# A change to a kernel

A Trainium2 kernel in Tile. Each change is traced through the code before it is run; then its result is given, and at the end why.

## The inputs

From the reference program:

~~~python
D_MODEL = 1024
BATCH = 1
SEQ = 256
DEPTH = 1
DEC_BATCH = 1
DEC_SEQ = 256
PAST_LEN = 128
N_META = 16
SSM_HEADS = 16
SSM_HEAD_DIM = 64
D_SSM = SSM_HEADS * SSM_HEAD_DIM
SSM_GROUPS = 2
HEADS_PER_GROUP = SSM_HEADS // SSM_GROUPS
D_STATE = 128
D_CONV = 5
D_CONV_CH = D_SSM + 2 * SSM_GROUPS * D_STATE
CHUNK = 128
META_PAD = CHUNK - N_META
MLA_HEADS = 8
QK_NOPE_DIM = 64
QK_ROPE_DIM = 32
V_HEAD_DIM = 64
Q_LORA_RANK = 384
KV_LORA_RANK = 256
D_ATTN = MLA_HEADS * V_HEAD_DIM
ROPE_THETA = 10000.0
Q_BLOCK = 128
D_MIX = D_SSM + D_ATTN
SPLIT_Z = D_SSM
SPLIT_XBC = SPLIT_Z + D_CONV_CH
SPLIT_DT = SPLIT_XBC + 2 * SSM_HEADS
SPLIT_CQ = SPLIT_DT + Q_LORA_RANK
SPLIT_CKV = SPLIT_CQ + KV_LORA_RANK
D_IN_PROJ = SPLIT_CKV + QK_ROPE_DIM
PEER_HEADS = 8
N_KEYS = 128
N_EXPERTS = N_KEYS * N_KEYS
PEER_TOPK = 16
D_KEY = 256
D_SUBKEY = D_KEY // 2
PEER_BLOCK = 256
DEEPNORM_ALPHA = (2.0 * DEPTH) ** 0.25
DEEPNORM_BETA = (8.0 * DEPTH) ** -0.25
EPS = 1e-5
~~~

The reference program's inputs, by name, type and shape:

~~~text
x_prompt: float32 [1, 256, 1024]
x_sample: float32 [1, 256, 1024]
meta_tokens: float32 [16, 1024]
ln_in_g: float32 [1024]
ln_in_b: float32 [1024]
w_in: float32 [1, 1024, 3264]
conv_w: float32 [1, 5, 1536]
conv_b: float32 [1, 1536]
dt_bias_fwd: float32 [1, 16]
dt_bias_bwd: float32 [1, 16]
a_log_fwd: float32 [1, 16]
a_log_bwd: float32 [1, 16]
d_skip: float32 [1, 16]
ssm_norm_g: float32 [1, 1024]
q_norm_g: float32 [1, 384]
w_uq: float32 [1, 384, 768]
kv_norm_g: float32 [1, 256]
w_ukv: float32 [1, 256, 1024]
attn_norm_g: float32 [1, 512]
w_out: float32 [1, 1536, 1024]
ln1_g: float32 [1, 1024]
ln1_b: float32 [1, 1024]
peer_w_query: float32 [1, 1024, 2048]
peer_sub_keys: float32 [1, 2, 8, 128, 128]
peer_u: float32 [1, 16384, 1024]
peer_v: float32 [1, 16384, 1024]
ln2_g: float32 [1, 1024]
ln2_b: float32 [1, 1024]
~~~

## The kernel

This version passes the check below. Parts that the changes do not touch are left out, as marked.

~~~python
import itertools
import math
from contextlib import ExitStack
import concourse.bass as bass
import concourse.tile as tile
from concourse import mybir
F32 = mybir.dt.float32
F32R = mybir.dt.float32r
I32 = mybir.dt.int32
F16 = mybir.dt.float16
U32 = mybir.dt.uint32
AF = mybir.ActivationFunctionType
OP = mybir.AluOpType
AX = mybir.AxisListType
PSUM = bass.MemoryType.PSUM
D = 1024
NM = 16
L = 272
T = 256
HS = 16
HA = 8
KEYS = 128
EPS = 1e-5
ALPHA = 2.0 ** 0.25
NCAND = 80
BIG = -3.0e38
GT = 0
ND = 384
GSC = 2.0 ** 14
GBB = 2
RES = 2
SPILL = 8
SP0 = 1
UPR = 2
RAWS = 3
GROWS = 5
NL = 4
VB, WHB = 2, 4
WARM, WARM_LN = 2, 2
GS = 0
TC = {"schedule_with_timeline_sim": True}
GDOWN, GUP, GLATE = 1.0, 2.0, 1.25
FIN = 116
EROWS, MRATE = 4, 0.8
HP = 400
RM, RS2, RM3, RS3, Q0 = 0.6, 0.6, 1.0, 0.7, 13
BANKS = (((3, 4, 5, 6), (), (0, 1, 2), (), (7,)), ((3, 4, 5), (6, 7), (0, 1, 2), (), (0, 1, 2)),
         ((3, 4, 5), (6, 7), (), (0, 1), (2,)), ((3, 4, 5), (6, 7), (0, 1), (), (2,)),
         ((3, 4), (6, 7), (2, 5), (0, 1), ()), ((3, 4, 5), (6, 7), (0, 1, 2), (), ()))
DEL = (3, 2)
SSA, SSM, SSX, SSY = "pd", "p", "p", "p"
WBUF = (3, 2)
ARAW = 3
# ... lines 54 to 56 left out
TILES = ((0, 16), (16, 128), (144, 128))
def build(ctx, tc, i, o):
    nc = tc.nc
    const = ctx.enter_context(tc.tile_pool(name="const", bufs=1))
    small = ctx.enter_context(tc.tile_pool(name="small", bufs=2))
    dram = ctx.enter_context(tc.tile_pool(name="dram", bufs=1, space=bass.MemoryType.DRAM))
    blk = ctx.enter_context(tc.tile_pool(name="blk", bufs=1))
    def pool(name, bufs, side="left", space=None):
        kw = {"space": space} if space is not None else {"side": side}
        return tc.tile_pool(name=name, bufs=bufs, reuse_waits="tile", **kw)
    def bcast_row(ap, n):
        return bass.AP(tensor=ap.tensor, offset=ap.offset, ap=[[0, 128], [1, n]])
    def cload(name, shape, src, eng=None):
        t = const.tile(shape, F32, name=name)
        (eng or nc.sync).dma_start(t, src)
        return t
# ... lines 73 to 75 left out
    sst = ExitStack()
    wst = ctx.enter_context(pool("wst", 1, "right"))
# ... lines 78 to 91 left out
    def ln_load(t):
        x = lnp.tile([128, D], F32, name="xin")
        nc.sync.dma_start(x, i[f"x{t // 2}"][(t % 2) * 128:(t % 2 + 1) * 128])
        return x
    eps = const.tile([128, 1], F32, name="eps")
    nc.vector.memset(eps, EPS)
    warm = small.tile([128, 1], F32, name="warm")
    nc.scalar.activation(warm, eps, AF.Sqrt)
    xin0.append(ln_load(0))
    xm = lnp.tile([128, 128], F32, name="xm", bufs=1)
    nc.scalar.dma_start(xm, i["meta"].rearrange("t (s d) -> (t s) d", s=8))
    for n, v in (("g", "ln_in_g"), ("b", "ln_in_b")):
        lnc["m" + n] = lnp.tile([128, 128], F32, name="m" + v, bufs=1)
# ... lines 105 to 108 left out
    for n, v in (("g", "ln_in_g"), ("b", "ln_in_b")):
        lnc[n] = lnp.tile([128, D], F32, name=v, bufs=1)
# ... lines 111 to 117 left out
    rope = ph.tile([128, L], F32, name="rope")
    nc.gpsimd.dma_start(rope, i["rope"])
    ones = const.tile([128, 128], F32, name="ones")
    nc.vector.memset(ones, 1.0)
    hd = [dram.tile([128, D], F32, name=f"hd{t}") for t in range(4)]
    zd = [dram.tile([128, D], F32, name=f"zd{t}") for t in range(4)]
    x1d = [dram.tile([128, D], F32, name=f"x1d{t}") for t in range(4)]
    gd = dram.tile([16, 128, ND // 16, 128], F32, name="gd")
    turn = {}
    def eng(phase, pattern):
        n = turn[phase] = turn.get(phase, -1) + 1
        return {"d": nc.vector, "p": nc.gpsimd}[pattern[n % len(pattern)]]
    def stream(src, n, lo_eng, own=None):
        p, x, nr, nb, W = own or (wst, "w", *WBUF, 1024)
        raw = p.tile([128, W], F32, name=x + "raw", bufs=nr)
        nc.sync.dma_start(raw[:, :n], src)
        hi = p.tile([128, W], F32R, name=x + "hi", bufs=nb)
        lo = p.tile([128, W], F32R, name=x + "lo", bufs=nb)
        nc.scalar.copy(hi[:, :n], raw[:, :n])
        lo_eng.tensor_tensor(lo[:, :n], raw[:, :n], hi[:, :n], op=OP.subtract)
        return hi[:, :n], lo[:, :n]
    raws = itertools.cycle(("wraw", "whi", "wraw", "wlo", "wraw", "whi", "wlo"))
    def whole(src, n, own=None):
        p, x, nr, W = own or (wst, None, None, 1024)
        name = next(raws) if own is None else x
        raw = p.tile([128, W], F32, name=name, bufs=nr or WBUF[name != "wraw"])
        nc.sync.dma_start(raw[:, :n], src)
        return raw[:, :n]
    def mm1(out, parts, n_done=0, n_all=None):
        n_all = n_all or len(parts)
        for n, (a, b) in enumerate(parts, n_done):
            nc.tensor.matmul(out, a, b, start=(n == 0), stop=(n == n_all - 1))
    def mm3(out, parts, n_done=0, n_all=None):
        n_all = n_all or 3 * len(parts)
        n = n_done
        for ah, al, bh, bl in parts:
            for a, b in ((ah, bh), (ah, bl), (al, bh)):
                nc.tensor.matmul(out, a, b, start=(n == 0), stop=(n == n_all - 1))
                n += 1
    def newton(out, w, P, n):
        v, t, y = (w[:P, q, :n] for q in range(3))
        nc.vector.tensor_single_scalar(t.bitcast(I32), v.bitcast(I32), 1, op=OP.logical_shift_right)
        nc.vector.tensor_scalar(y.bitcast(I32), t.bitcast(I32), -1.0, float(0x5F3759DF), op0=OP.mult, op1=OP.add)
        for it in range(3):
            if n == 1:
                nc.vector.scalar_tensor_tensor(t, y, v, y, op0=OP.mult, op1=OP.mult)
            else:
                nc.vector.tensor_tensor(t, y, v, op=OP.mult)
                nc.vector.tensor_tensor(t, t, y, op=OP.mult)
            nc.vector.tensor_scalar(t, t, -0.5, 1.5, op0=OP.mult, op1=OP.add)
            nc.vector.tensor_tensor(out if it == 2 else y, y, t, op=OP.mult)
    def rstd_of(out, ms, P, scale, n=1):
        w = small.tile([128, 3, 2], F32, name="nr")
        nc.vector.tensor_scalar(w[:P, 0, :n], ms, scale, EPS, op0=OP.mult, op1=OP.add)
        newton(out, w, P, n)
    def rstd_act(out, var, P):
        nc.scalar.activation(out, var, AF.Sqrt, bias=eps[:P], scale=1.0)
        nc.vector.reciprocal(out, out)
    def ln_stats(x, act=False):
        st = small.tile([128, 2, 6], F32, name="ln_st")
        mv = small.tile([128, 2], F32, name="ln_mv")
        rs = small.tile([128, 1], F32, name="ln_rs", bufs=4)
        P = 128
# ... lines 181 to 187 left out
        return mv, rs
    def layer_norm(dst, x, P, g, b, stats=None):
        mv, rs = stats or ln_stats(x)
        for c in range(2):
            cl = slice(c * 512, (c + 1) * 512)
            nc.vector.scalar_tensor_tensor(dst[:P, cl], x[:P, cl], mv[:P, 0:1], g[:P, cl], op0=OP.subtract, op1=OP.mult)
            nc.vector.scalar_tensor_tensor(dst[:P, cl], dst[:P, cl], rs[:P], b[:P, cl], op0=OP.mult, op1=OP.add)
    def transpose_split(pt, src, P, k0, dsts):
        for j in range(4):
            nc.tensor.transpose(pt[:, j, :P], src[:P, (k0 + j) * 128:(k0 + j + 1) * 128], ident[:P, :P])
        for hi, lo in dsts:
            nc.scalar.copy(hi, pt[:, :, :P])
            nc.vector.tensor_tensor(lo, pt[:, :, :P], hi, op=OP.subtract)
    def transpose_all(pt, src, k0, dst):
        for j in range(4):
            nc.tensor.transpose(pt[:, j], src[:, (k0 + j) * 128:(k0 + j + 1) * 128], ident)
        nc.scalar.copy(dst, pt)
    def transpose_gain(pt, src, k0, dst, g):
        for j in range(4):
            nc.tensor.transpose(pt[:, j], src[:, (k0 + j) * 128:(k0 + j + 1) * 128], ident)
        nc.vector.tensor_tensor(dst, pt, g.to_broadcast([128, 4, 128]), op=OP.mult)
    def blk_tile(shape):
        return blk.tile(shape, F32, name="blk", bufs=4)
    xbc = [blk_tile([128, 12, L])]
    yn = [blk_tile([128, 12, T])]
    misc = [ph.tile([128, L], F32, name="misc0")]
    pp = ctx.enter_context(pool("pp", 1, space=PSUM))
    def banks(*ns):
        it = itertools.cycle(ns)
        return lambda: pp.tile([128, 512], F32, name=f"bank{next(it)}")
    pu_bank = banks(0, 1)
    sets, held = {}, {}
    def phase(n):
        for k, b in enumerate(BANKS[n]):
            if b != held.get(k):
                held[k] = b
                sets[k] = banks(*b)
    def pm():
        return sets[2]()
    def at():
        return sets[0]()
    def sa():
        return sets[1]()
    def wa():
        return sets[3]()
    def mp():
        return sets[4]()
    phase(0)
    def quad(p):
        return p.rearrange("p (a b) -> p a b", a=4)
    hT = [(q.tile([128, 8, L], F32R, name=f"hT{s}"), blk.tile([128, 8, L], F32R, name="blk", bufs=4))
          for s, q in ((0, pha), (1, phb))]
    cqkv = {}
    def ln_meta():
        st = small.tile([128, 6], F32, name="lm_st")
        mv = small.tile([128, 4], F32, name="lm_mv")
        nc.vector.bn_stats(st, xm)
        nc.vector.bn_aggr(mv[:, 0:2], st)
        pt = at()
# ... lines 247 to 251 left out
        rs = small.tile([128, 1], F32, name="ln_rs", bufs=4)
# ... lines 253 to 255 left out
        pt = at()
        nc.tensor.transpose(pt[:, :128], xm, ident)
        for hi, lo in hT:
# ... lines 259 to 261 left out
    def ln_in(ts):
# ... lines 263 to 271 left out
        for t in ts:
            h = lnp.tile([128, D], F32, name="hln")
# ... lines 274 to 280 left out
    KT = ((0, 96), (96, 96), (192, 80))
    sc = 1.0 / math.sqrt(96.0)
    AOWN = (mw, "araw", ARAW, 512)
    def mla(s):
        for _ in range(DEL[s]):
            yield 1
        cn, rs = cqkv[s]
        dg = mw.tile([96, 96], F32, name="dg", bufs=1)
# ... lines 289 to 292 left out
        Rk = mw.tile([64, L], F32, name="sq", bufs=1)
        nc.scalar.copy(Rk, pR[:64, :L])
        scr = small.tile([128, 2], F32, name="scr")
        nc.vector.tensor_scalar(scr, rs[:, 0:2], sc, None, op0=OP.mult)
        kT = md.tile([128, HA, L], F32, name="kT")
        V = md.tile([96, 3, 512], F32, name="V")
# ... lines 299 to 319 left out
        ob = [mw.tile([128, 512], F32, name="ob") for _ in range(2)]
        for h in range(HA):
# ... lines 322 to 324 left out
            qT = mw.tile([128, T], F32, name="qT")
            nc.scalar.copy(qT[0:64], pq[0:64, :T])
            nc.vector.tensor_tensor(qT[64:128], pq[64:128, :T], rope[64:128, NM:], op=OP.mult)
            for t in range(2):
                ps = at()
                nc.tensor.matmul(ps[:, :L], qT[:, t * 128:(t + 1) * 128], kT[:, h], start=True, stop=True)
                mx = small.tile([128, 2], F32, name="mx")
                nc.vector.tensor_reduce(mx[:, 0:1], ps[:, :L], axis=AX.X, op=OP.max)
                nc.vector.tensor_scalar(mx[:, 0:1], mx[:, 0:1], scr[:, t:t + 1], -1.0, op0=OP.mult, op1=OP.mult)
                Pm = mw.tile([128, 288], F32, name="Pm")
# ... lines 335 to 339 left out
                PT = mw.tile([96, 3, 128], F32, name="PT")
                nc.scalar.copy(PT, p2[:96, :384].rearrange("p (a b) -> p a b", a=3))
                rv = small.tile([128, 1], F32, name="rv")
# ... lines 343 to 348 left out
        r = small.tile([128, 2], F32, name="mlr")
        for t in range(2):
            jk = mw.tile([128, 512], F16, name="sq", bufs=1)
# ... lines 352 to 357 left out
    def gate(s, c):
# ... lines 359 to 362 left out
        for t in range(2):
# ... lines 364 to 366 left out
            th = phw.tile([128, L], F32, name="th", bufs=2)[:, :256]
            nc.scalar.activation(th, pz, AF.Tanh, scale=0.5)
            zt = phw.tile([128, L], F32, name="cv")[:, :256]
# ... lines 370 to 372 left out
    def win(s):
        H, Lo = hT[s]
        for u in (W1 if s else W0):
# ... lines 376 to 381 left out
            if u < 12:
                cv = phw.tile([128, L], F32, name="cv")
# ... lines 384 to 389 left out
                th = phw.tile([128, L], F32, name="th", bufs=2)
# ... lines 391 to 394 left out
            else:
                k = u - 13
                if k == 0:
                    cqkv[s] = ph.tile([128, 5, L], F32, name="cn"), small.tile([128, 5], F32, name="rs")
# ... lines 399 to 402 left out
                sq = phw.tile([128, L], F32, name="sq", bufs=3)
# ... lines 404 to 413 left out
                if k == 4:
                    w = small.tile([128, 3, 5], F32, name="nrq")
# ... lines 416 to 420 left out
    def step(gen, n=1):
        for _ in range(n):
            if next(gen, None) is None:
                return False
        return True
    def mix(main, *others):
        acc = [0.0] * len(others)
        n = 0
        for _ in main:
            for q, (g, rate) in enumerate(others):
                acc[q] += rate
                while acc[q] >= 1.0:
                    acc[q] -= 1.0
                    step(g)
    ss_p = []
    ssp, sse = {}, {}
    def ssd_prep(s):
        pb_ = sa if s else at
        def tmp():
            if s:
                return ss_p[1].tile([128, 512], F32, name="A2", bufs=1)
            return phw.tile([128, L], F32, name="cv")
        dt = sp.tile([128, 3, 32], F32, name="dt")
        dA = sp.tile([128, 3, 32], F32, name="dA")
        nc.gpsimd.memset(dt, 0.0)
        pt = pb_()
# ... lines 447 to 475 left out
        rd = dram.tile([HS, 512], F32, name=f"rd{s}")
# ... lines 477 to 486 left out
        cs = sp.tile([128, 8, 32], F32, name="cs")
        ex = sp.tile([128, 8, 32], F32, name="ex")
# ... lines 489 to 494 left out
        ex0 = sp.tile([NM, 2, 32], F32, name="ex0")
        nc.scalar.activation(ex0, pc0[:NM, :64].rearrange("p (a b) -> p a b", a=2), AF.Exp)
        xw = sp.tile([128, 4, HS], F32, name="xw")
# ... lines 498 to 502 left out
    def ssd(s):
        sd, sw = ss_p
        X = xbc[s]
# ... lines 506 to 508 left out
        yg = [sd.tile([128, D], F32, name=f"y{j}") for j in range(2)]
        ss = small.tile([128, 2, 2], F32, name="ss")
        for g in range(2):
            Bt, Ct = X[:, 8 + g], X[:, 10 + g]
            raw, mf, mb = [], {}, {}
            for j, (c0, P) in enumerate(TILES):
                pb = sa()
                nc.tensor.matmul(pb[:P, :256], Bt[:, c0:c0 + P], Ct[:, NM:], start=True, stop=True)
                r = sw.tile([128, 256], F32, name=f"cb{j}", bufs=1)
                nc.scalar.copy(r[:P], pb[:P, :256])
                raw.append(r)
                if j:
                    dcol = slice((j - 1) * 128, j * 128)
                    mf[j] = sw.tile([128, 128], F32, name=f"mf{j}", bufs=1)
                    mb[j] = sw.tile([128, 128], F32, name=f"mb{j}", bufs=1)
# ... lines 524 to 526 left out
            for j, (c0, P) in enumerate(TILES):
# ... lines 528 to 530 left out
                xx = sw.tile([128, 512], F32, name=f"xt{j}", bufs=1)
# ... lines 532 to 534 left out
            def scaled(j, w):
                P = TILES[j][1]
                t = sw.tile([128, 512], F32, name="xs_s")
                eng("ssx", SSX).tensor_tensor(t[:P].rearrange("p (h d) -> p h d", h=8),
                                        xt[j][:P].rearrange("p (h d) -> p h d", h=8),
                                        w[:P, hs, None].to_broadcast([P, 8, 64]), op=OP.mult)
                return t
            for j in (1, 2):
                dcol = slice((j - 1) * 128, j * 128)
                pd = sa()
                for q in range(2):
                    R = sw.tile([128, 4, 2, 128], F32, name="R", bufs=1)
                    nc.sync.dma_start(R, bass.AP(tensor=rd.tensor,
                                                 offset=rd.offset + (g * 8 + q * 4) * 512 + (j - 1) * 128,
                                                 ap=[[0, 128], [256, 8], [1, 128]]))
                    A = sw.tile([128, 4, 128], F32, name="A")
                    A2 = quad(sw.tile([128, 512], F32, name="A2", bufs=1))
                    Dm = sw.tile([128, 4, 128], F32, name="Dm")
                    for hh in range(4):
                        h = g * 8 + q * 4 + hh
                        cf = cs[:, (j - 1) * 4, h:h + 1]
                        cb = cs[:, (j - 1) * 4 + 1, HS + h:HS + h + 1]
                        nc.scalar.activation(A[:, hh], R[:, hh, 0], AF.Relu, bias=cf, scale=-1.0)
                        nc.vector.tensor_scalar(A2[:, hh], R[:, hh, 1], cb, 0.0, op0=OP.subtract, op1=OP.max)
                        nc.scalar.activation(Dm[:, hh], mf[j], AF.Copy, scale=dt[:, j, h:h + 1])
                        nc.vector.scalar_tensor_tensor(Dm[:, hh], mb[j], dt[:, j, HS + h:HS + h + 1], Dm[:, hh],
                                                       op0=OP.mult, op1=OP.add)
                    eng("ssa", SSA).tensor_tensor(A, A, A2, op=OP.add)
                    nc.scalar.activation(A, A, AF.Exp, scale=-1.0)
                    eng("ssm", SSM).tensor_tensor(A, A, Dm, op=OP.mult)
                    for hh in range(4):
                        sl = slice((q * 4 + hh) * 64, (q * 4 + hh + 1) * 64)
                        nc.tensor.matmul(pd[:, sl], A[:, hh], xt[j][:, sl], start=True, stop=True)
                    yield 1
                pf = sa()
                x0 = scaled(0, xw[:, j - 1])
                nc.tensor.matmul(pf, raw[0][:NM, dcol], x0[:NM], start=True, stop=(j == 1))
                if j == 2:
                    x1 = scaled(1, xw[:, 2])
                    nc.tensor.matmul(pf, raw[1][:, dcol], x1, start=False, stop=True)
                y = yg[j - 1][:, g * 512:(g + 1) * 512]
                yv = y.rearrange("p (h d) -> p h d", h=8)
                t2 = sw.tile([128, 512], F32, name="t2")
# ... lines 578 to 584 left out
                if j == 1:
                    pb2 = sa()
                    x2 = scaled(2, xw[:, 3])
                    nc.tensor.matmul(pb2, raw[2][:, dcol], x2, start=True, stop=True)
                    t3 = sw.tile([128, 512], F32, name="t2")
                    nc.vector.tensor_tensor(t3.rearrange("p (h d) -> p h d", h=8),
# ... lines 591 to 594 left out
                zt = sw.tile([128, 512], F32, name="t2")
                nc.sync.dma_start(zt, zd[2 * s + j - 1][:, g * 512:(g + 1) * 512])
                nc.vector.scalar_tensor_tensor(y, y, 0.5, zt, op0=OP.mult, op1=OP.mult)
                nc.scalar.activation(zt, y, AF.Square, accum_out=ss[:, j - 1, g:g + 1])
                yield 1
        sse[s] = yg, ss
    def ssd_end(s):
        yg, ss = sse.pop(s)
        r = small.tile([128, 2], F32, name="ssr")
        nc.vector.tensor_tensor(r, ss[:, :, 0], ss[:, :, 1], op=OP.add)
        rstd_of(r, r, 128, 1.0 / D, 2)
        for k0 in (0, 4):
            for j in range(2):
                ysl = yg[j][:, k0 * 128:(k0 + 4) * 128]
                if j:
                    nc.vector.tensor_scalar(ysl, ysl, r[:, j:j + 1], None, op0=OP.mult)
                else:
                    nc.scalar.activation(ysl, ysl, AF.Copy, scale=r[:, j:j + 1])
                transpose_gain(quad(sa()), yg[j], k0, yn[s][:, k0:k0 + 4, j * 128:(j + 1) * 128], gssm[:, k0:k0 + 4, None])
    lq = {}
    KK = (8, 9, 10, 11, 0, 1, 2, 3, 4, 5, 6, 7)
    class Wout:
        def __init__(self, s, bank, tbank):
            self.s, self.bank, self.tbank, self.xf, self.lows = s, bank, tbank, None, []
        def prod(self, acc, t, n, w):
            k = KK[n]
            mm1(acc, [(yn[self.s][:, k, t * 128:(t + 1) * 128], w[:, (k % 2) * 512:(k % 2 + 1) * 512])], n_done=n, n_all=12)
        def weight(self, c, n):
            return whole(i["w_out"][c, KK[n] // 2], 1024)
        def rows(self):
            h = self.h = blk_tile([128, 3, D])
            for t in range(2):
                nc.sync.dma_start(h[:, t], hd[2 * self.s + t])
            nc.scalar.dma_start(h[:, 2], bcast_row(i["ln1_g"], D))
            if self.s == 0:
                lq["b"] = gp.tile([128, D], F32, name="x1g")
                nc.scalar.dma_start(lq["b"], bcast_row(i["ln1_b"], D))
        def first(self):
            self.acc = [self.bank() for t in range(2)]
            for n in range(0, 12, 2):
                w = self.weight(0, n)
                for t in range(2):
                    self.prod(self.acc[t], t, n, w)
                    self.prod(self.acc[t], t, n + 1, w)
                yield 1
        def add(self, t, c):
            x = self.h[:, t, c * 512:(c + 1) * 512]
            nc.vector.scalar_tensor_tensor(x, x, ALPHA, self.acc[t], op0=OP.mult, op1=OP.add)
        def load2(self):
            self.ws = [self.weight(1, n) for n in range(0, 12, 2)]
        def second(self, t):
            self.acc[t] = self.bank()
            for n in range(12):
                self.prod(self.acc[t], t, n, self.ws[n // 2])
                if n % 4 == 3:
                    yield 1
        def norm(self, t):
            x = self.h[:, t]
            layer_norm(x, x, 128, self.h[:, 2], lq["b"], ln_stats(x, True) if self.s else None)
            (nc.gpsimd if self.s else nc.sync).dma_start(x1d[2 * self.s + t], x)
        def turn(self, t):
            s = self.s
            xf = self.xf = lq[f"x{s}"] = self.xf or blk_tile([128, 8, T])
            c0 = (2 * s + t - 1) * 128
            lows = self.lows
            for k0 in (0, 4):
                pt = quad(self.tbank())
                for j in range(4):
                    nc.tensor.transpose(pt[:, j], self.h[:, t, (k0 + j) * 128:(k0 + j + 1) * 128], ident)
                nc.scalar.copy(xf[:, k0:k0 + 4, t * 128:(t + 1) * 128], pt)
                if s:
                    hi, lo = (x[:, k0:k0 + 4, c0:c0 + 128] for x in (x1T_hi, x1T_lo))
                    nc.scalar.copy(hi, pt)
                    lows.append((lo, pt, hi))
    def wout(s):
        o = Wout(s, wa, at)
        yield from o.first()
        o.rows()
        with tc.high_priority(offset=HP):
            for t in range(2):
                o.add(t, 0)
        o.load2()
        for t in range(2):
            yield from o.second(t)
            with tc.high_priority(offset=HP):
                o.add(t, 1)
                o.norm(t)
                o.turn(t)
            yield 1
    def top16(t, hh, S):
        v, ix = tv[t][:, hh], ti[t][:, hh]
        nc.vector.max(v[:, 0:8], S)
        nc.vector.max_index(ix[:, 0:8], v[:, 0:8], S)
        S2 = rt2.tile([128, 128], F32, name="S2")
        nc.vector.match_replace(S2, v[:, 0:8], S, BIG)
        nc.vector.max(v[:, 8:16], S2)
        nc.vector.max_index(ix[:, 8:16], v[:, 8:16], S2)
    def queries(s, n):
        for hh in range(n):
            key = rt2.tile([128, 128], F32, name="key")
            nc.sync.dma_start(key, i["keysT"][:, hh])
            w = whole(i["w_q"][hh], 1024).rearrange("p (k m) -> p k m", k=8)
            pq = pm()[:, :T]
            mm1(pq, [(w[:, k], lq[f"x{s}"][:, k]) for k in range(8)])
            qs = rt2.tile([128, T], F32, name="qs")
            nc.scalar.copy(qs, pq)
            psc = quad(at())
            for t in range(2):
                nc.tensor.matmul(psc[:, t], qs[:, t * 128:(t + 1) * 128], key, start=True, stop=True)
            for t in range(2):
                top16(2 * s + t, hh, psc[:, t])
            yield 1
    qk, qw, qq = {}, {}, {}
    def qload(hh):
        if hh < 16:
            qk[hh] = qp.tile([128, 128], F32, name="qkey", bufs=3)
            nc.sync.dma_start(qk[hh], i["keysT"][:, hh])
            qw[hh] = whole(i["w_q"][hh], 1024, (qp, "qraw", 3, 1024)).rearrange("p (k m) -> p k m", k=8)
    def qproj(s, hh):
        if hh < 16:
            pq = qbank()[:, :T]
            w = qw.pop(hh)
            mm1(pq, [(w[:, k], lq[f"x{s}"][:, k]) for k in range(8)])
            qq[hh] = rt2.tile([128, T], F32, name="qs")
            nc.scalar.copy(qq[hh], pq)
    def qtop(s, hh):
        psc, qs, key = quad(pbank()), qq.pop(hh), qk.pop(hh)
        for t in range(2):
            nc.tensor.matmul(psc[:, t], qs[:, t * 128:(t + 1) * 128], key, start=True, stop=True)
        for t in range(2):
            top16(2 * s + t, hh, psc[:, t])
    slots, bank, stg1, stgd = {}, {"f": sa}, [], []
    def route(t):
        V = nc.vector
        v = tv[t].rearrange("p (h a) k -> p h a k", a=2)
        cand = rp.tile([128, 8, NCAND], F32, name="cand")
# ... lines 731 to 736 left out
        tops = rp.tile([128, 8, 16], F32, name="tops")
        topp = rp.tile([128, 8, 16], U32, name="topp")
        tf = rp.tile([128, 2, 128, 2], F16, name="tf")
        tix = ti[t].rearrange("p (h a) k -> p h a k", a=2)
        for half in range(2):
            nc.scalar.copy(tf[:, half].rearrange("p (h k) b -> p h k b", h=8),
                           tix[:, :, half, :, None].to_broadcast([128, 8, 16, 2]))
        for h in range(8):
            V.max(tops[:, h, 0:8], cand[:, h])
            V.max_index(topp[:, h, 0:8], tops[:, h, 0:8], cand[:, h])
            c2 = rp.tile([128, NCAND], F32, name="c2")
# ... lines 748 to 752 left out
        sh = cand.rearrange("p h c -> p (h c)")[:, 128:256].rearrange("p (h k) -> p h k", h=8)
        V.tensor_tensor(sh, tops, tops[:, :, 0:1].to_broadcast([128, 8, 16]), op=OP.subtract)
        nc.scalar.activation(sh, sh, AF.Exp)
        q2 = cand.rearrange("p h c -> p (h c)")[:, :128].rearrange("p (h k) -> p h k", h=8).bitcast(U32)
        nc.gpsimd.memset(q2, 1)
        yield 1
        w = rp.tile([128, 4, 8, 16], U32, name="dec")
        ab = rp.tile([128, 2, 8, 16], F16, name="ab")
# ... lines 761 to 766 left out
        V.tensor_tensor(x, q, x, op=OP.logical_shift_left)
        V.tensor_tensor(ab[:, 1], r, x, op=OP.subtract)
        V.tensor_tensor(x, q2, grp, op=OP.logical_shift_left)
        V.tensor_single_scalar(x, x, 1, op=OP.logical_shift_right)
        V.tensor_tensor(ab[:, 0], x, q, op=OP.add)
        sm = small.tile([128, 8], F32, name="sm")
        V.tensor_reduce(sm, sh, axis=AX.X, op=OP.add)
        V.reciprocal(sm, sm)
        ij = rp.tile([128, 3, 128], F32, name="ij")
        gate = ggate if t == GT else ij[:, 2]
        V.tensor_tensor(gate.rearrange("p (h k) -> p h k", h=8), sh,
                        sm[:, :, None].to_broadcast([128, 8, 16]), op=OP.mult)
# ... lines 779 to 781 left out
        for half in range(2):
            eq = rp.tile([128, 8, 16, 16], F16, name="lq")
# ... lines 784 to 796 left out
        def turn():
            for q in range(3):
                nc.tensor.transpose(pT[:, q], ij[:, q], ident)
        late.append(turn)
        yield 1
        ijT = rp.tile([128, 4, 128, 2], F16, name="ijT", bufs=2)
        nc.vector.tensor_copy(ijT[:, 0:3], pT[:, 0:3, :, None].to_broadcast([128, 3, 128, 2]))
        nc.vector.tensor_tensor(ijT[:, 3], pT[:, 2, :, None].to_broadcast([128, 128, 2]), ijT[:, 2], op=OP.subtract)
        slots[t] = ijT
        yield 1
    def gunits(t):
        stg = {}
        def unit(b, hb):
            oh = []
            def hot():
                c = b * 16 + hb * 8
                iot = iotaR.rearrange("p (a b) -> p a b", b=2)[:, None].to_broadcast([128, 8, 64, 2])
                oh.extend(gb.tile([128, 8, 128], F16, name=n) for n in ("ohb", "oha", "ohg"))
                vb, va, vg = (x.rearrange("p e (a b) -> p e a b", b=2) for x in oh)
                it, jt, g0, g1 = (slots[t][:, x, c:c + 8, None, :].to_broadcast([128, 8, 64, 2]) for x in range(4))
                nc.vector.tensor_tensor(vb, iot, jt, op=OP.is_equal)
                nc.vector.tensor_tensor(va, iot, it, op=OP.is_equal)
                nc.vector.tensor_tensor(vg, va, g0, op=OP.mult)
                nc.vector.tensor_tensor(va, va, g1, op=OP.mult)
            def fill():
                ohb, oha, ohg = oh
                if hb == 0:
                    stg[b] = stg1[0].tile([128, 128, 16], F32, name="stg", bufs=2)
                for q4 in range(2):
                    pg = quad(bank["f"]())
                    for q in range(4):
                        e = q4 * 4 + q
                        nc.tensor.matmul(pg[:, q], ohb[:, e], ohg[:, e], start=True, stop=False)
                        nc.tensor.matmul(pg[:, q], ohb[:, e], oha[:, e], start=False, stop=True)
                    e0 = hb * 8 + q4 * 4
                    nc.scalar.activation(stg[b][:, :, e0:e0 + 4], pg.rearrange("p q i -> p i q"), AF.Copy,
# ... lines 833 to 838 left out
    for _ in ln_in((0, 1)):
# ... lines 840 to 842 left out
    for n in range(WARM_LN):
        nc.tensor.matmul(pw, ident, xin0[1][:, :512], start=True, stop=True)
    lnb = ln_in((2, 3))
    w0 = win(0)
    for n in range(6):
        step(w0)
        if n == 0:
            dtb, aneg, dskip = (sp.tile([128, n], F32, name=f"head{q}") for q, n in enumerate((32, 32, HS)))
            for t, v, n_ in ((dtb, "dt_bias", 32), (aneg, "a_log", 32), (dskip, "d_skip", HS)):
                nc.sync.dma_start(t, bcast_row(i[v], n_))
            notTI = sp.tile([128, 128], F32, name="notTI")
            notTE = sp.tile([128, 128], F32, name="notTE")
            nc.gpsimd.tensor_scalar(notTI, TI, -1.0, 1.0, op0=OP.mult, op1=OP.add)
            nc.gpsimd.tensor_scalar(notTE, TE, -1.0, 1.0, op0=OP.mult, op1=OP.add)
            nc.scalar.activation(aneg, aneg, AF.Exp)
            nc.vector.tensor_scalar(aneg, aneg, -1.0, None, op0=OP.mult)
# ... lines 859 to 869 left out
    step(lnb, 10)
    ln.close()
    phase(1)
    ss_p.extend((sst.enter_context(pool("sd", 1)), sst.enter_context(pool("sw", 2))))
    misc.append(ss_p[0].tile([128, L], F32, name="misc1"))
    xbc.append(blk_tile([128, 12, L]))
    w1, sd0, mla1 = win(1), ssd(0), mla(1)
    mix(w1, (sd0, RS), (mla1, RM1))
    step(sd0, 100)
    ssd_end(0)
    s1b.close()
    yn.append(blk_tile([128, 12, T]))
    phase(2)
    tv = [rt1.tile([128, 16, 16], F32, name=f"tv{t}") for t in range(4)]
    ti = [rt1.tile([128, 16, 16], U32, name=f"ti{t}") for t in range(4)]
    sd1 = ssd(1)
    mix(wout(0), (mla1, RM), (sd1, RS2))
    phase(3)
    mix(queries(0, Q0), (mla1, RM3), (sd1, RS3))
    step(mla1, 100)
    step(sd1, 100)
    s1.close()
    phase(4)
    xt_pool = ctx.enter_context(pool("x1Tp", 1, "right"))
    x1T_hi = xt_pool.tile([128, 8, ND], F32R, name="x1T_hi")
    x1T_lo = xt_pool.tile([128, 8, ND], F32R, name="x1T_lo")
    rt = ExitStack()
    rp = rt.enter_context(pool("rp", 1, "right"))
    er = rt.enter_context(pool("er", 1, "right"))
    eidx = gp.tile([128, 128], I32, name="eidx")
    ggate = gp.tile([128, 128], F32, name="ggate")
    act = gp.tile([128, 128], F32, name="act")
    iotaA = rp.tile([128, 16, 16], F16, name="iotaA")
    nc.gpsimd.iota(iotaA, pattern=[[1, 16], [0, 16]], base=0, channel_multiplier=0, allow_small_or_imprecise_dtypes=True)
    x1_1 = lq["x0"][:, :, 128:256]
    nc.scalar.copy(x1T_hi[:, :, 0:128], x1_1)
    nc.vector.tensor_tensor(x1T_lo[:, :, 0:128], x1_1, x1T_hi[:, :, 0:128], op=OP.subtract)
    def chain(*parts):
        for f, t in parts:
            for _ in f(t):
                yield 1
    rows = {}
    def gather(n):
        if n < 256:
            p, nb = (dw[0], GROWS) if dw else (er, EROWS)
            rows[n] = p.tile([128, D], F32, name="grow", bufs=nb)
            nc.gpsimd.indirect_dma_start(out=rows[n], out_offset=None, in_=i["uv"[n // 128]],
                                         in_offset=bass.IndirectOffsetOnAxis(ap=eidx[:, n % 128:n % 128 + 1], axis=0))
    nxt = [0]
    def ask():
        while nxt[0] < 256 and len(rows) < (GROWS if dw else EROWS) and not hold:
            gather(nxt[0])
            nxt[0] += 1
    def gathered():
        for n in range(256):
# ... lines 925 to 929 left out
            if n < 128:
                nc.vector.scalar_tensor_tensor(r, r, 1.0, x1g, op0=OP.mult, op1=OP.mult, accum_out=act[:, k:k + 1])
            else:
                nc.vector.scalar_tensor_tensor(x1g, r, act[:, k:k + 1], x1g, op0=OP.mult, op1=OP.add)
            if n == 127:
# ... lines 935 to 941 left out
    hdr = {g: dram.tile([128, 8 * ND], F32, name=f"hdr{g}") for g in range(RES, RES + SPILL)}
    def reload(g):
        hblk[g] = blk_tile([128, 8, ND])
        nc.sync.dma_start(hblk[g].rearrange("p c t -> p (c t)"), hdr[g])
    acc = []
    ur, uw, vr, vw = {}, {}, {}, {}
    def uload(c):
        if c < 128:
            ur[c] = wst.tile([128, 1024], F32, name="wraw", bufs=WBUF[0])
            nc.sync.dma_start(ur[c], i["uT"][c])
    def up_tile(c, name):
        if ahead[0] == 2 and c % 3 == 2:
            return qp.tile([128, 1024], F32R, name=f"x{name}", bufs=1)
        return wst.tile([128, 1024], F32R, name=name, bufs=WBUF[1])
    def uhigh(c):
        if c < 128:
            hi = up_tile(c, "whi")
            nc.scalar.copy(hi, ur[c])
            uw[c] = [hi]
    def ulow(c):
        if c < 128:
            lo = up_tile(c, "wlo")
            nc.vector.tensor_tensor(lo, ur.pop(c), uw[c][0], op=OP.subtract)
            uw[c].append(lo)
    def usplit(c):
        uhigh(c)
        ulow(c)
    def umul(c):
        hi, lo = (x.rearrange("p (k m) -> p k m", k=8) for x in uw.pop(c))
        pu = pu_bank()[:, :ND]
        mm3(pu, [(hi[:, k], lo[:, k], x1T_hi[:, k, :ND], x1T_lo[:, k, :ND]) for k in range(8)])
        if c % 8 == 0:
            hblk[c // 8] = blk_tile([128, 8, ND])
        def evict():
            nc.scalar.activation(hblk[c // 8][:, c % 8], pu, AF.Gelu)
            if c % 8 == 7 and c // 8 in hdr:
                nc.scalar.dma_start(hdr[c // 8], hblk[c // 8].rearrange("p c t -> p (c t)"))
        return evict
    def gload(g, q=None):
        if g < 16:
            gblk[g] = stgd[0].tile([128, ND // 16, 8, 16], F32, name="stg", bufs=2)
            (q or nc.sync).dma_start(gblk[g].rearrange("p b i t -> p (b i t)"), gd[g].rearrange("p b x -> p (b x)"))
    def vload(c):
        if c < 128:
            vr[c] = dw[0].tile([128, D], F32, name="vraw", bufs=RAWS)
            nc.sync.dma_start(vr[c], i["v"][c * 128:(c + 1) * 128])
    def vsplit(c):
        if c >= 128:
            return
        raw = vr.pop(c)
        if c < 126:
            hi, lo = (dw[0].tile([128, D], F32R, name=n, bufs=VB) for n in ("vhi", "vlo"))
        else:
            hi, lo = (wst.tile([128, D], F32R, name=n, bufs=WBUF[1]) for n in ("whi", "wlo"))
        w = dw[0].tile([128, ND], F32, name="w")
        wh = dw[0].tile([128, ND], F32R, name="wh", bufs=WHB)
        wl = dw[0].tile([128, ND], F32R, name="wl", bufs=WHB)
        nc.scalar.copy(hi, raw)
        nc.vector.tensor_tensor(w.rearrange("p (b t) -> p b t", t=16),
                                hblk[c // 8][:, c % 8].rearrange("p (b t) -> p b t", t=16),
                                gblk[c // 8][:, :, c % 8], op=OP.mult)
        nc.scalar.copy(wh, w)
        nc.vector.tensor_tensor(lo, raw, hi, op=OP.subtract)
        nc.vector.tensor_tensor(wl, w, wh, op=OP.subtract)
        vw[c] = wh, wl, hi, lo
    def outer(c, t, wh, wl, hi, lo, qs=(0, 1)):
        tl = slice(t * 128, (t + 1) * 128)
        for q in qs:
            ql = slice(q * 512, (q + 1) * 512)
            mm3(acc[2 * t + q], [(wh[:, tl], wl[:, tl], hi[:, ql], lo[:, ql])], n_done=3 * c, n_all=384)
    def finish(t, h, ops=()):
        T_ = t + 1 if ops else GT
        st = small.tile([128, 2, 6], F32, name="ln_st")
        mv = small.tile([128, 2], F32, name="ln_mv")
        rs = small.tile([128, 1], F32, name="ln_rs", bufs=4)
        cls = [slice(c * 512, (c + 1) * 512) for c in range(2)]
        for c in range(2):
            for n, k in enumerate(ops, 124):
                outer(n, t, *vw[k], qs=(c,))
            if ops:
                nc.vector.scalar_tensor_tensor(h[:, cls[c]], h[:, cls[c]], ALPHA, acc[2 * t + c], op0=OP.mult, op1=OP.add)
            nc.vector.bn_stats(st[:, c], h[:, cls[c]])
        nc.vector.bn_aggr(mv, st)
        rstd_act(rs, mv[:, 1:2], 128)
        if T_ < 2 and ops:
            nm = small.tile([128, 1], F32, name="ln_nm")
            nc.vector.tensor_scalar(nm, mv[:, 0:1], rs, -1.0, op0=OP.mult, op1=OP.mult)
        for c in range(2):
            x = h[:, cls[c]]
            if c == 1 and T_ < 2 and ops:
                nc.scalar.activation(x, x, AF.Identity, bias=nm, scale=rs)
                nc.gpsimd.tensor_tensor(x, x, gb2[:, 0, cls[c]], op=OP.mult)
                nc.gpsimd.tensor_tensor(x, x, gb2[:, 1, cls[c]], op=OP.add)
            else:
                nc.vector.scalar_tensor_tensor(x, x, mv[:, 0:1], gb2[:, 0, cls[c]], op0=OP.subtract, op1=OP.mult)
                nc.vector.scalar_tensor_tensor(x, x, rs, gb2[:, 1, cls[c]], op0=OP.mult, op1=OP.add)
            ((nc.sync, nc.scalar)[c] if ops else nc.gpsimd).dma_start(o[f"y{T_ // 2}"][(T_ % 2) * 128:(T_ % 2 + 1) * 128, cls[c]], x)
    def pace(x):
        pace.acc += x
        while pace.acc >= 1.0:
            pace.acc -= 1.0
            step(gg)
    pace.acc = 0.0
    phase(5)
    stx = ExitStack()
    cu, n_up = 0, 8 * (RES + SPILL)
    qbank, pbank = banks(2, 3), banks(4, 5)
# ... lines 1049 to 1051 left out
    def upto(q, n, f):
        while nl[q] <= n:
            f(nl[q])
            nl[q] += 1
    def unit(u, rate, is_up=True, first=False):
        nonlocal cu
        hot, fill = u
        c = cu if is_up and cu < n_up else None
        if c is not None:
            cu += 1
            upto(0, c + ahead[0] + 1, uload)
            upto(1, c + ahead[0], uhigh)
        if not first:
            hot()
        if c is not None:
            umul(c)()
        while late:
            late.pop()()
        if c is not None:
            upto(2, c + ahead[0], ulow)
        if first:
            hot()
        if fill:
            late.append(fill)
        pace(rate)
    def rsteps(t):
        g = route(t)
        return [(lambda: step(g), None) for _ in range(6 if t == GT else 7)]
    wide = banks(2, 3, 4, 5, 6, 7)
    def merge(a, b):
        out, k = [], 0
        for n, u in enumerate(a):
            while k < len(b) and k * len(a) <= n * len(b):
                out.append(b[k])
                k += 1
            out.append(u)
        return out + b[k:]
    with tc.manual_schedule():
        wo = Wout(1, banks(0, 1, 2, 3), banks(4, 5, 6, 7))
        wo.rows()
        f = wo.first()
        step(f, 2)
        ssd_end(1)
        step(f, 100)
        sst.close()
        stg1.append(stx.enter_context(pool("stg1", 1)))
        gb = rt.enter_context(pool("gb", GBB, "right"))
        qp = rt.enter_context(pool("qp", 1, "right"))
        iotaR = gb.tile([128, 128], F16, name="iotaR", bufs=1)
        nc.gpsimd.iota(iotaR, pattern=[[1, 128]], base=0, channel_multiplier=0, allow_small_or_imprecise_dtypes=True)
        wo.load2()
        for h in range(Q0, 16):
            qload(h)
        for t in range(2):
            wo.add(t, 0)
        for t in range(2):
            for _ in wo.second(t):
                pass
        qbank, pbank = banks(0, 1), banks(2, 3)
        for t in range(2):
            wo.add(t, 1)
            wo.norm(t)
        upto(0, 2, uload)
        qproj(0, Q0)
        wo.turn(0)
        qproj(0, Q0 + 1)
        wo.turn(1)
        for lo, pt, hi in wo.lows:
            nc.vector.tensor_tensor(lo, pt, hi, op=OP.subtract)
        qtop(0, Q0)
        qproj(0, Q0 + 2)
        qload(0)
        qload(1)
        qtop(0, Q0 + 1)
        x1g = gp.tile([128, D], F32, name="x1g")
        nc.sync.dma_start(x1g, x1d[GT])
        upto(1, 0, uhigh)
        upto(2, 0, ulow)
        qbank, pbank = banks(2, 3), banks(4, 5)
        qproj(1, 0)
        qtop(0, Q0 + 2)
        upto(1, 1, uhigh)
        upto(2, 1, ulow)
        g1 = gunits(1)
        for h, u in enumerate(rsteps(1) + rsteps(GT) + g1[:3]):
            qload(h + 2)
            qtop(1, h)
            qproj(1, h + 1)
            unit(u, 0.0, first=u[1] is None)
        us = merge(g1[3:], rsteps(2)) + merge(gunits(2), rsteps(3)) + gunits(3)
        for n, u in enumerate(us):
            bank["f"] = wide
            if n == len(us) - 4:
                ahead[0] = 1
            unit(u, 0.0 if u[1] is None else MRATE, first=u[1] is None)
        while late:
            late.pop()()
        hold.append(1)
        while rows:
            step(gg)
        rt.close()
        stx.close()
        rtl.close()
        dw.append(ctx.enter_context(pool("dw", 2, "right")))
        stgd.append(ctx.enter_context(pool("stgd", 1)))
        acc.extend(banks(n)() for n in range(2, 8))
        nop = (lambda: None, None)
        unit(nop, 0.0)
        gload(0, nc.gpsimd)
        for n in range(2):
            unit(nop, 0.0)
# ... lines 1163 to 1167 left out
        for c in range(128 - NL):
            if c % 8 == 2:
                gload(c // 8 + 1)
            if c % 8 == 4 and c // 8 + 2 in hdr:
                reload(c // 8 + 2)
            if c == 1:
# ... lines 1174 to 1177 left out
            if 2 < c < FIN + 4:
                pace(GDOWN if c < 104 else GLATE)
            elif c == FIN + 4:
                step(gg, 1000)
# ... lines 1182 to 1192 left out
            if c == FIN:
# ... lines 1194 to 1199 left out
                warm2 = small.tile([128, 1], F32, name="warm")
# ... lines 1201 to 1248 left out
def kernel(**inputs):
# ... lines 1250 to 1254 left out
    ins = {k: nc.dram_tensor(f"in_{k}", v.shape, mybir.dt.from_np(v.dtype), kind="ExternalInput").ap()
           for k, v in arrays.items()}
    outs = {f"y{s}": nc.dram_tensor(f"out_y{s}", (T, D), F32, kind="ExternalOutput").ap() for s in range(2)}
# ... lines 1258 to 1263 left out
~~~

## The check

Each version is built for the chip and then run in the instruction-level simulator with its race detector on. The run must end, and the outputs must be finite and agree with the reference within bounds. A version can fail by a data race, a semaphore race, a deadlock, NaN or inf, wrong values, a read of memory that it has not written, or a refusal by the build. The simulator fills memory that was never written with NaN and refuses most reads of bytes that still belong to an earlier tile. Tile gives a tile its slot at its first write; tiles of one tag take their slots in the order in which the code first writes them, while other ready work may be reordered; a deadlock over slots is found when the kernel is built.

## Change 1, to the kernel above

~~~diff
--- before.py
+++ after.py
@@ -616,11 +616,34 @@
     class Wout:
         def __init__(self, s, bank, tbank):
             self.s, self.bank, self.tbank, self.xf, self.lows = s, bank, tbank, None, []
+        def halves(self, p):
+            y = yn[self.s]
+            self.yh = p.tile([128, 8, T], F32R, name="yh")
+            self.yl = blk.tile([128, 8, T], F32R, name="blk", bufs=4)
+            for k0 in (0, 4):
+                for t in range(2):
+                    sl = (slice(None), slice(k0, k0 + 4), slice(t * 128, (t + 1) * 128))
+                    nc.scalar.copy(self.yh[sl], y[sl])
+                    nc.vector.tensor_tensor(self.yl[sl], y[sl], self.yh[sl], op=OP.subtract)
         def prod(self, acc, t, n, w):
             k = KK[n]
-            mm1(acc, [(yn[self.s][:, k, t * 128:(t + 1) * 128], w[:, (k % 2) * 512:(k % 2 + 1) * 512])], n_done=n, n_all=12)
-        def weight(self, c, n):
-            return whole(i["w_out"][c, KK[n] // 2], 1024)
+            sl, wl = slice(t * 128, (t + 1) * 128), slice((k % 2) * 512, (k % 2 + 1) * 512)
+            if self.s == 0 or n < 4:
+                mm1(acc, [(yn[self.s][:, k, sl], w[:, wl])], n_done=n, n_all=28 if self.s else 12)
+            else:
+                mm3(acc, [(self.yh[:, k, sl], self.yl[:, k, sl], w[0][:, wl], w[1][:, wl])], n_done=3 * n - 8, n_all=28)
+        def weight(self, c, n, p=None):
+            src = i["w_out"][c, KK[n] // 2]
+            if self.s == 0 or n < 4:
+                return whole(src, 1024, p and (p, f"wor{n}", 1, 1024))
+            if p is None:
+                return stream(src, 1024, nc.vector)
+            raw = wst.tile([128, 1024], F32, name="wraw", bufs=WBUF[0])
+            nc.sync.dma_start(raw, src)
+            hi, lo = (p.tile([128, 1024], F32R, name=f"wo{x}{n}") for x in ("hi", "lo"))
+            nc.scalar.copy(hi, raw)
+            nc.vector.tensor_tensor(lo, raw, hi, op=OP.subtract)
+            return hi, lo
         def rows(self):
             h = self.h = blk_tile([128, 3, D])
             for t in range(2):
@@ -640,8 +663,8 @@
         def add(self, t, c):
             x = self.h[:, t, c * 512:(c + 1) * 512]
             nc.vector.scalar_tensor_tensor(x, x, ALPHA, self.acc[t], op0=OP.mult, op1=OP.add)
-        def load2(self):
-            self.ws = [self.weight(1, n) for n in range(0, 12, 2)]
+        def load2(self, p=None):
+            self.ws = [self.weight(1, n, p) for n in range(0, 12, 2)]
         def second(self, t):
             self.acc[t] = self.bank()
             for n in range(12):
@@ -654,7 +677,10 @@
             (nc.gpsimd if self.s else nc.sync).dma_start(x1d[2 * self.s + t], x)
         def turn(self, t):
             s = self.s
-            xf = self.xf = lq[f"x{s}"] = self.xf or blk_tile([128, 8, T])
+            if self.xf is None:
+                self.xf = [blk.tile([128, 8, T], F32 if s else F32R, name="blk", bufs=4) for _ in range(2 - s)]
+                lq[f"x{s}"] = self.xf[0] if s else self.xf
+            xf = self.xf[0]
             c0 = (2 * s + t - 1) * 128
             lows = self.lows
             for k0 in (0, 4):
@@ -666,6 +692,9 @@
                     hi, lo = (x[:, k0:k0 + 4, c0:c0 + 128] for x in (x1T_hi, x1T_lo))
                     nc.scalar.copy(hi, pt)
                     lows.append((lo, pt, hi))
+                else:
+                    hi, lo = (x[:, k0:k0 + 4, t * 128:(t + 1) * 128] for x in self.xf)
+                    nc.vector.tensor_tensor(lo, pt, hi, op=OP.subtract)
     def wout(s):
         o = Wout(s, wa, at)
         yield from o.first()
@@ -693,9 +722,10 @@
         for hh in range(n):
             key = rt2.tile([128, 128], F32, name="key")
             nc.sync.dma_start(key, i["keysT"][:, hh])
-            w = whole(i["w_q"][hh], 1024).rearrange("p (k m) -> p k m", k=8)
+            wh, wl = (x.rearrange("p (k m) -> p k m", k=8) for x in stream(i["w_q"][hh], 1024, nc.vector))
+            xh, xl = lq[f"x{s}"]
             pq = pm()[:, :T]
-            mm1(pq, [(w[:, k], lq[f"x{s}"][:, k]) for k in range(8)])
+            mm3(pq, [(wh[:, k], wl[:, k], xh[:, k], xl[:, k]) for k in range(8)])
             qs = rt2.tile([128, T], F32, name="qs")
             nc.scalar.copy(qs, pq)
             psc = quad(at())
@@ -710,11 +740,22 @@
             qk[hh] = qp.tile([128, 128], F32, name="qkey", bufs=3)
             nc.sync.dma_start(qk[hh], i["keysT"][:, hh])
             qw[hh] = whole(i["w_q"][hh], 1024, (qp, "qraw", 3, 1024)).rearrange("p (k m) -> p k m", k=8)
+    def qhalf(hh):
+        raw = qw[hh]
+        hi, lo = (wst.tile([128, 1024], F32R, name=f"w{x}", bufs=WBUF[1]).rearrange("p (k m) -> p k m", k=8)
+                  for x in ("hi", "lo"))
+        nc.scalar.copy(hi, raw)
+        nc.vector.tensor_tensor(lo, raw, hi, op=OP.subtract)
+        qw[hh] = hi, lo
     def qproj(s, hh):
         if hh < 16:
             pq = qbank()[:, :T]
             w = qw.pop(hh)
-            mm1(pq, [(w[:, k], lq[f"x{s}"][:, k]) for k in range(8)])
+            x = lq[f"x{s}"]
+            if s:
+                mm1(pq, [(w[:, k], x[:, k]) for k in range(8)])
+            else:
+                mm3(pq, [(w[0][:, k], w[1][:, k], x[0][:, k], x[1][:, k]) for k in range(8)])
             qq[hh] = rt2.tile([128, T], F32, name="qs")
             nc.scalar.copy(qq[hh], pq)
     def qtop(s, hh):
@@ -895,15 +936,13 @@
     x1T_lo = xt_pool.tile([128, 8, ND], F32R, name="x1T_lo")
     rt = ExitStack()
     rp = rt.enter_context(pool("rp", 1, "right"))
-    er = rt.enter_context(pool("er", 1, "right"))
     eidx = gp.tile([128, 128], I32, name="eidx")
     ggate = gp.tile([128, 128], F32, name="ggate")
     act = gp.tile([128, 128], F32, name="act")
     iotaA = rp.tile([128, 16, 16], F16, name="iotaA")
     nc.gpsimd.iota(iotaA, pattern=[[1, 16], [0, 16]], base=0, channel_multiplier=0, allow_small_or_imprecise_dtypes=True)
-    x1_1 = lq["x0"][:, :, 128:256]
-    nc.scalar.copy(x1T_hi[:, :, 0:128], x1_1)
-    nc.vector.tensor_tensor(x1T_lo[:, :, 0:128], x1_1, x1T_hi[:, :, 0:128], op=OP.subtract)
+    for dst, src in zip((x1T_hi, x1T_lo), lq["x0"]):
+        nc.scalar.copy(dst[:, :, 0:128], src[:, :, 128:256])
     def chain(*parts):
         for f, t in parts:
             for _ in f(t):
@@ -951,7 +990,7 @@
             nc.sync.dma_start(ur[c], i["uT"][c])
     def up_tile(c, name):
         if ahead[0] == 2 and c % 3 == 2:
-            return qp.tile([128, 1024], F32R, name=f"x{name}", bufs=1)
+            return ux.tile([128, 1024], F32R, name=f"x{name}", bufs=1)
         return wst.tile([128, 1024], F32R, name=name, bufs=WBUF[1])
     def uhigh(c):
         if c < 128:
@@ -1092,21 +1131,29 @@
         f = wo.first()
         step(f, 2)
         ssd_end(1)
+        sst.close()
+        wos = ExitStack()
+        wop = wos.enter_context(pool("wop", 1))
+        qp = rt.enter_context(pool("qp", 1, "right"))
+        wo.halves(wop)
         step(f, 100)
-        sst.close()
-        stg1.append(stx.enter_context(pool("stg1", 1)))
-        gb = rt.enter_context(pool("gb", GBB, "right"))
-        qp = rt.enter_context(pool("qp", 1, "right"))
-        iotaR = gb.tile([128, 128], F16, name="iotaR", bufs=1)
-        nc.gpsimd.iota(iotaR, pattern=[[1, 128]], base=0, channel_multiplier=0, allow_small_or_imprecise_dtypes=True)
-        wo.load2()
+        wo.load2(wop)
         for h in range(Q0, 16):
             qload(h)
         for t in range(2):
             wo.add(t, 0)
+        qhalf(Q0)
+        qhalf(Q0 + 1)
         for t in range(2):
             for _ in wo.second(t):
                 pass
+        wos.close()
+        stg1.append(stx.enter_context(pool("stg1", 1)))
+        er = rt.enter_context(pool("er", 1, "right"))
+        gb = rt.enter_context(pool("gb", GBB, "right"))
+        ux = rt.enter_context(pool("ux", 1, "right"))
+        iotaR = gb.tile([128, 128], F16, name="iotaR", bufs=1)
+        nc.gpsimd.iota(iotaR, pattern=[[1, 128]], base=0, channel_multiplier=0, allow_small_or_imprecise_dtypes=True)
         qbank, pbank = banks(0, 1), banks(2, 3)
         for t in range(2):
             wo.add(t, 1)
@@ -1119,6 +1166,7 @@
         for lo, pt, hi in wo.lows:
             nc.vector.tensor_tensor(lo, pt, hi, op=OP.subtract)
         qtop(0, Q0)
+        qhalf(Q0 + 2)
         qproj(0, Q0 + 2)
         qload(0)
         qload(1)
~~~

### Trace

1. The diff, in order.
- `halves(p)`: new `yh` (pool `p`, F32R [128,8,256]) and new `yl` (tag `blk`, bufs 4).
- `prod`: s=1 uses 1 product for n<4 and 3 products after; `n_all=28`.
- `weight`: three routes, namely `whole`, `stream`, or tiles `wohi{n}`/`wolo{n}` in `p`. `load2` passes `p`.
- `turn`: s=0 makes two F32R `blk` tiles, s=1 makes one F32; a `lo` subtract from PSUM is added for s=0.
- `queries`: `stream` and `mm3` over the pair in `lq["x0"]`.
- `qhalf` (new): splits `qw[hh]` into `whi`/`wlo`. `qproj` branches on `s`.
- `er` is opened later; the x1T halves are copied from `lq["x0"]`; `up_tile` uses pool `ux`.
- Manual section: `sst.close()` is earlier, `wop`/`qp` open, `halves`, `load2(wop)`, `qhalf` calls, `wos.close()`, then `stg1`, `er`, `gb`, `ux`.

2. Accumulation counts for s=1. n=0..3 take matmul indices 0..3. n=4 gives `n_done=3*4-8=4`, indices 4,5,6. n=7 gives 13,14,15. n=11 gives 25,26,27, and `n == n_all - 1` is 27. One start and one stop per group. For s=0, `n_all=12` is unchanged. The counts agree.

3. Indices and producers in `prod`. `KK[4..11]` is 0..7, inside the 8 blocks of `yh`/`yl`. `KK[0..3]` is 8..11, read from `yn[1]` directly as F32. `step(f, 2)` runs n=0 and n=2 only, so blocks 0..7 are first read after `ssd_end(1)` and `halves`. `halves` covers k0=0,4 and t=0,1, which is the whole of both tiles. No read precedes its writer.

4. Operand legality. `stream`, `qhalf` and `weight` write F32R by ScalarE copy and VectorE subtract, SBUF to SBUF. In `turn`, `nc.vector.tensor_tensor(lo, pt, hi, op=OP.subtract)` has one PSUM input and one SBUF input, within the Trainium skill's PSUM rule of at most one PSUM tensor input for VectorE. `mm3` gets F32R on both sides; `mm1` gets F32 on both sides. Mixing the two within one accumulation group still writes fp32 to the same PSUM bank with a single start. Nothing illegal shows.

5. Weight slots in `load2(wop)`. n=0,2 go to `wor0`,`wor2`; n=4,6,8,10 go through `wraw` (3 slots), each released after its subtract, into eight distinct `wohi`/`wolo` tiles. `qhalf(13)` and `qhalf(14)` take `whi`/`wlo` slots 1 and 2, free once `first()` has consumed its streams. `qhalf(15)` comes after `qproj(0, Q0)` and `qproj(0, Q0 + 1)`, so slots free up again. Before it, `upto(0, 2, uload)` writes only `wraw`: three tiles. `upto(1, 0, uhigh)` comes after `qproj(0, Q0 + 2)` in the code. No cycle on these tags.

6. Space. `wop` holds yh 8192 bytes, wor 2×4096 and wohi/wolo 8×4096, 49152 bytes in all. While it is open, `stg1` (2×8192), `er` (4×4096), `gb` and the former x-tiles of `qp` (2×4096) are absent. The full total cannot be formed, because lines with pools are left out.

7. Tag `blk`, 4 slots, first part. Who is alive at `turn(0)` of `wout(0)`? `yn[0]` (still read by `second(1)`), `xbc[1]` (read by `ssd(1)`), `h` of s=0, and now `xf` hi. That is four. The `xf` lo subtract is a fifth first write. Must it stop everything? The next release is `yn[0]`, after the twelve products of `second(1)`. Those write a bank of set 3 (0,1), freed by `add(1, 0)`, and read weights already requested by `load2`; none of them reads `xf` lo. This part is outside `manual_schedule`, so they can be placed ahead of the waiting subtract, which then gets `yn[0]`'s slot. The pt bank in set 0 is held longer, but `second(1)` does not use that set. A delay, not a cycle on the printed lines.

8. Tag `blk` at the start of the manual section. `h` of s=0 is last read by the transposes of `turn(1)` and is freed. `xbc[1]` is last read by `ssd(1)`, finished at `step(sd1, 100)`. Left alive, besides `yn[1]`, which is counted below: `xf0` hi and `xf0` lo. `wo.rows()` first writes `h1`, the third in this count. `yn[1]` is taken at its first write, by an `mla(1)` line that is left out or at the latest by `ssd_end(1)`: the fourth. All four slots are now held: xf0hi, xf0lo, h1, yn1.

9. Then `wo.halves(wop)` runs `self.yl = blk.tile(... name="blk", bufs=4)`, first written by the first VectorE subtract. Which of the four can be released before it?
- xf0hi/xf0lo: read by the x1T copies, by `queries(0, Q0)`, and by `qproj(0, Q0)`, `qproj(0, Q0 + 1)`, `qproj(0, Q0 + 2)` with `x[0][:, k], x[1][:, k]`. Q0 is 13 and `hh < 16` holds, so three projections read both tiles, all placed after `wo.second`.
- h1: read by `wo.add(t, 0)`, `add(t, 1)`, `norm` and `turn`, all later.
- yn1: read by this very subtract (`y[sl]`), and for n<4 by `second(t)` later.

None is free.

10. Can the later readers go first? `add(t, 0)` needs `acc`, which needs `first()` to finish; its n=4..11 products read `yl`. `norm` and `turn` follow those. `yn1` waits for `second`, whose n≥4 products read `yl` too. `qproj(0, 13..15)` does not depend on `yl` through data, but it stands after `second(t)` on TensorE, after products that read `yl`; its weights come from `qhalf`, after the `halves` subtracts on VectorE. The order inside `tc.manual_schedule()` is the written one. So the subtract waits for a release that comes only after instructions behind it: a closed cycle.

11. Does the old count fit? Formerly at this point: xf0 (one), h1, yn1, and the next first write was `xf1` in `turn(0)`, the fourth. The change adds two tiles, xf0lo and yl, making five at `halves`. `yh` was put in `wop`, `yl` was not. No printed line raises the 4.

12. Remaining places. `ux` is opened before the first `up_tile` with c%3==2, and `er` before the first gather in unit work after `rsteps`. `wos.close()` comes after `second` was issued, with the pool's tile waits on reuse. The x1T copies read both halves after `turn(1)`. These close.

13. Weighing. The fifth `blk` tile in `halves` is certain under the written order and is found when slots are assigned at build, before any values exist. The step 7 pressure is only a delay. A space refusal remains possible, since that sum cannot be formed. The forecast is a deadlock over the `blk` slots.

Verdict before the run: it deadlocks (chance of passing: 7 in 100).

### Result

The version deadlocked.

~~~text
DeadlockException: Deadlock detected!
Tile wraw_5330 (needed by I-5331, InstDMACopy from kernel.py::133) is waiting for a slot of tag 'wraw' (without tag= or offset=, a tile's tag is its name) of pool 'wst' (bufs=3); all of that tag's slots are held by wraw_5276, wraw_5294, wraw_5312.
Tile blk_5267 (needed by I-5269, InstTensorTensor from kernel.py::627) is waiting for a slot of tag 'blk' (without tag= or offset=, a tile's tag is its name) of pool 'blk' (bufs=4); all of that tag's slots are held by blk_3537, blk_3952, blk_3953, blk_5193.
Tile whi_5314 (needed by I-5316, InstTensorCopy from kernel.py::136) is waiting for a slot of tag 'whi' (without tag= or offset=, a tile's tag is its name) of pool 'wst' (bufs=2); all of that tag's slots are held by whi_5278, whi_5296.
If the tiles on a line above must be live at the same time, raise bufs= for their tag or give some of them another tag.
  line 1306, in kernel: with tile.TileContext(nc, **TC) as tc:
~~~

## Trying a fix

Step 9 found it: blk_5267 is `yl`, needed by I-5269; the four named `blk` holders are both `xf0` halves, `h1` and `yn[1]`. The `wraw` and `whi` waits follow. Writing `h1` after `second` leaves `yl` a slot without enlarging `wop`.

~~~diff
--- before.py
+++ after.py
@@ -1128,5 +1128,4 @@
     with tc.manual_schedule():
         wo = Wout(1, banks(0, 1, 2, 3), banks(4, 5, 6, 7))
-        wo.rows()
         f = wo.first()
         step(f, 2)
@@ -1141,6 +1140,5 @@
         for h in range(Q0, 16):
             qload(h)
-        for t in range(2):
-            wo.add(t, 0)
+        acc0 = list(wo.acc)
         qhalf(Q0)
         qhalf(Q0 + 1)
@@ -1149,4 +1147,9 @@
                 pass
         wos.close()
+        wo.rows()
+        acc1, wo.acc = wo.acc, acc0
+        for t in range(2):
+            wo.add(t, 0)
+        wo.acc = acc1
         stg1.append(stx.enter_context(pool("stg1", 1)))
         er = rt.enter_context(pool("er", 1, "right"))
~~~

At `halves` three `blk` tiles live and `yl` is the fourth. After `second`, `yn[1]` and `yl` free two slots for `h1` and `xf1`. The first sums wait in banks 0 and 1, while `second` uses 2 and 3; both adds precede `qproj` reusing 0 and 1. SBUF sizes do not grow. Still open are the hidden pool total, a left-out user of `h1`, and routing values from the split products. A pass is likelier than not. Chance of passing: 72 in 100.

The patched version passed the check.

The run confirms the cure: a free slot for `yl` removes the deadlock, and the pool total and values passed too. The patched version was not run on a chip. It gives up loading `h1` and the first adds ahead of `second`, and holds banks 0 and 1 longer; the split products stay. The holders' roles in the cause are inferred, since the message names tiles only. Giving `yl` another pool would be another place to mend, if the pools then still fit in SBUF.

## Why change 1 failed

The rule is in the code and the message: tag `blk` has `bufs=4`, and a fifth tile gets no slot while four have readers still to come behind it.

Before the change, the s=0 activations were one tile. With `h1` and `yn[1]` that made three, so the fourth slot was left for `xf1`, and nothing in the s=1 products needed a further `blk` tile.

On a chip. The build stops while the instructions are being ordered, so no program exists and nothing reaches a chip.

The trace in hindsight. The forecast was right, by the real cause. Steps 8 to 10 decided it: four `blk` holders counted at `halves`, then their later readers placed behind products that read `yl`. Step 11's count, step 2's indices up to 27 and step 6's 49152 bytes recount correctly.

Step 9 rightly found `h1` held, but its first use is `add(t, 0)`, and no product of `second` reads it. That is why its write could move.

Step 7 rested on scheduler freedom. The message shows that ordering got past that point. Step 13's doubt about space is settled by the patched version, which leaves `wop` at the size that step 6 gives and passed. Step 5 looked for cycles only within the weight tags; the `whi` and `wraw` waits come from outside them, through the stalled `yl`.

To carry over. When a change splits a tile into halves or adds a tile under a shared tag, list at each new first write every tile of that tag with readers still to come, and compare with `bufs`. In a manually ordered section, check whether those readers stand behind the new tile's first write or its consumers, and whether a holder is written earlier than its first reader needs.
